# A change to a kernel

A Trainium2 kernel in Tile. Each change is traced through the code before it is run; then its result is given, and at the end why.

## The inputs

From the reference program:

~~~python
D_MODEL = 2048
BATCH = 1
SEQ = 512
DEPTH = 1
N_MIXERS = 2
GRID_W = 64
N_HEADS = 16
HEAD_DIM = D_MODEL // N_HEADS
WIN_H_MAX = 8
WIN_W = 16
CONV_WIDTH = 31
D_FF = 4 * D_MODEL
N_CONV_LAYERS = (DEPTH + N_MIXERS - 1) // N_MIXERS
N_NA_LAYERS = DEPTH // N_MIXERS
NORM_EPS = 1e-5
kernel_name = "hybrid_conformer_natten_encoder"
_drawn_inputs = setup_inputs
def setup_inputs(seed: int = 0) -> dict:
    key = jax.random.key(seed)
    ks = jax.random.split(key, 24)
    def nrm(k, shape, scale):
        return jax.random.normal(k, shape, jnp.float32) * scale
    d = D_MODEL
    return {
        "x": nrm(ks[0], (BATCH, SEQ, d), 1.0),
        "norm_mix_g": 1.0 + nrm(ks[1], (DEPTH, d), 0.02),
        "norm_ffn_g": 1.0 + nrm(ks[2], (DEPTH, d), 0.02),
        "final_norm_g": 1.0 + nrm(ks[3], (d,), 0.02),
        "conv_w_pw1": nrm(ks[4], (N_CONV_LAYERS, d, 2 * d), d ** -0.5),
        "conv_b_pw1": nrm(ks[5], (N_CONV_LAYERS, 2 * d), 0.02),
        "conv_w_dw": nrm(ks[6], (N_CONV_LAYERS, CONV_WIDTH, d), CONV_WIDTH ** -0.5),
        "conv_b_dw": nrm(ks[7], (N_CONV_LAYERS, d), 0.02),
        "conv_ln_g": 1.0 + nrm(ks[8], (N_CONV_LAYERS, d), 0.02),
        "conv_ln_b": nrm(ks[9], (N_CONV_LAYERS, d), 0.02),
        "conv_w_pw2": nrm(ks[10], (N_CONV_LAYERS, d, d), d ** -0.5),
        "conv_b_pw2": nrm(ks[11], (N_CONV_LAYERS, d), 0.02),
        "na_w_qkv": nrm(ks[12], (N_NA_LAYERS, d, 3 * d), d ** -0.5),
        "na_b_qkv": nrm(ks[13], (N_NA_LAYERS, 3 * d), 0.02),
        "na_rpb": nrm(ks[14], (N_NA_LAYERS, N_HEADS, 2 * WIN_H_MAX - 1, 2 * WIN_W - 1), 0.1),
        "na_w_o": nrm(ks[15], (N_NA_LAYERS, d, d), d ** -0.5),
        "na_b_o": nrm(ks[16], (N_NA_LAYERS, d), 0.02),
        "ffn_w_up": nrm(ks[17], (DEPTH, d, D_FF), d ** -0.5),
        "ffn_w_down": nrm(ks[18], (DEPTH, D_FF, d), D_FF ** -0.5),
    }
def setup_inputs(seed=0):
    import zlib
    import numpy as np
    out = dict(_drawn_inputs(seed))
    spreads = {}
    factors = {'norm_mix_g': 4.394,
     'norm_ffn_g': 3.32,
     'final_norm_g': 8.683,
     'conv_b_pw1': 4.394,
     'conv_ln_g': 4.199,
     'conv_ln_b': 4.88,
     'conv_b_pw2': 3.203,
     'conv_b_dw': 7.13}
    for name, (base, spread) in spreads.items():
        noise = np.random.default_rng([zlib.crc32(name.encode()), seed]).standard_normal(out[name].shape)
        drawn = base * np.exp(spread * noise) if base else spread * noise
        out[name] = __import__('jax').numpy.asarray(drawn.astype(out[name].dtype))
    for name, factor in factors.items():
        out[name] = (out[name] * factor).astype(out[name].dtype)
    return out
~~~

## The kernel

This version passes the check below.

~~~python
from contextlib import ExitStack
import concourse.bass as bass
import concourse.tile as tile
from concourse import mybir
from concourse.masks import make_identity
from concourse._compat import with_exitstack
F32 = mybir.dt.float32
F32R = mybir.dt.float32r
AF = mybir.ActivationFunctionType
ALU = mybir.AluOpType
PSUM = bass.MemoryType.PSUM
P = 128
T = 512
D = 2048
DFF = 8192
NK = D // P
CW = 31
HALF = CW // 2
UW = T + CW - 1
EPS = 1e-5
C_GMIX, C_GFFN, C_GFIN, C_BA, C_BG, C_BDW, C_LNG, C_LNB, C_BPW2 = (16 * i for i in range(9))
HT = T // 2
EDGE = HT + 16
WBUFS = 3
FORM_AT = {(0, 2): 6, (1, 0): 7}
FIRST_UNITS = [(u, p) for u in range(2) for p in range(3)] + [(0, 3), (1, 3)]
POOL_TAPS = [5, 5, 6, 5] * 3 + [6, 5, 9]
LAST_POOL, LAST_PE = (7, 9), (7, 8)
PE_TAPS = max(LAST_PE)
SHIFT_FROM = 2
WARM = 8
FIRST_POOL = 8
SUM_AT, SCALE_AT = (0, 15), (1, 13)
PE_AT = (2, 4)
SPLIT_AT = (1, 4)
NEXT_AT = 7
TAIL = (20, 7, 4, 2, 3)
LN_AT = ((0, 2, 2), (0, 3, 0), (0, 3, 1))
UNIT = 256
N_UNITS = DFF // UNIT
FIN_POOL = (4, 8), ()
@with_exitstack
def conformer_layer(ctx: ExitStack, tc: tile.TileContext, xT, vecs, wdw, w1, w2, wupb, wdn, outT):
    nc = tc.nc
    const = ctx.enter_context(tc.tile_pool(name="const", bufs=1))
    acts = ctx.enter_context(tc.tile_pool(name="acts", bufs=1))
    wpool = ctx.enter_context(tc.tile_pool(name="wpool", bufs=WBUFS))
    pp = ctx.enter_context(tc.tile_pool(name="pp", bufs=1, space=PSUM))
    ctx.enter_context(tc.manual_schedule(engines={mybir.EngineType.PE}))
    vec = const.tile([P, 144], F32, name="vec")
    ones = const.tile([P, P], F32, name="ones")
    nc.vector.memset(ones, 1.0)
    ident = const.tile([P, P], F32, name="ident")
    make_identity(nc, ident)
    tiny = const.tile([P, 1], F32, name="tiny")
    nc.scalar.activation(out=tiny, in_=ones[:, 0:1], func=AF.Sigmoid)
    invd = const.tile([P, 2], F32, name="invd")
    nc.vector.memset(invd[:, 0:1], 1.0 / D)
    nc.vector.memset(invd[:, 1:2], -1.0 / D)
    nmean = const.tile([P, P], F32, name="nmean")
    nc.vector.memset(nmean, -1.0 / P)
    mhalf = const.tile([P, 4], F32, name="mhalf")
    nc.vector.memset(mhalf, -0.5)
    slots = [acts.tile([P, 7, T], F32R, name=f"slot{i}") for i in range(5)]
    def hl(k):
        return tuple(slots[n // 7][:, n % 7, :] for n in (2 * k, 2 * k + 1))
    def col(base, k):
        return vec[:, base + k : base + k + 1]
    pieces = []
    w1v = w1.rearrange("(k p) (s c) -> p s k c", p=P, s=2)
    for k in range(0, NK, 2):
        pieces.append((w1v[:, :, k : k + 2, 0 : 2 * P], [P, 2, 2, 2 * P]))
    for j in range(2, NK):
        for k in range(0, NK, 4):
            pieces.append((w1v[:, :, k : k + 4, j * P : (j + 1) * P], [P, 2, 4, P]))
    n_p1 = len(pieces)
    def wide(w, r0, c0):
        pieces.append((w[r0 : r0 + 2 * P, c0 : c0 + 512].rearrange("(k p) c -> p k c", p=P), [P, 2, 512]))
    for g in range(4):
        for k in range(0, NK, 2):
            wide(w2, k * P, g * 512)
    BLOCKS = [P, 2, 4, P]
    piece_of = {}
    def up_piece(u, p):
        piece_of[u, p] = len(pieces)
        pieces.append((wupb[u, p], BLOCKS))
    def down_pieces(units):
        for g in range(4):
            for u in units:
                wide(wdn, u * UNIT, g * 512)
    jobs = [("up", FIRST_UNITS)]
    for u in range(2, N_UNITS):
        jobs.append(("up", [(u, p) for p in range(4)]))
        if u % 2 == 0 and 2 <= u < N_UNITS - 2:
            jobs.append(("down", (u - 2, u - 1)))
    jobs.append(("down", tuple(range(N_UNITS - 4, N_UNITS))))
    for kind, what in jobs:
        if kind == "up":
            for u, p in what:
                up_piece(u, p)
        else:
            down_pieces(what)
    raws, prepped = {}, {}
    state = {"raw": 0, "prep": 0}
    def fetch(upto):
        while state["raw"] < min(upto, len(pieces)):
            i = state["raw"]
            src, shape = pieces[i]
            r = wtile(i, "wr", F32)
            if i < n_p1:
                for s in range(2):
                    nc.sync.dma_start(out=r[:, s], in_=src[:, s])
            elif shape is BLOCKS:
                nc.sync.dma_start(out=r.rearrange("p a b c -> p (a b c)"), in_=src)
            else:
                nc.sync.dma_start(out=r, in_=src)
            raws[i] = r
            state["raw"] += 1
    def home(i, tag):
        if i == n_p1 and tag != "wr":
            return ph1, tag, 1
        if (i < n_p1 and i % 4 == 3) or i == n_p1 + 4:
            return ph1, tag + "4", 1
        return wpool, tag, WBUFS
    def wtile(i, tag, dtype, shape=None):
        pool, tag, bufs = home(i, tag)
        return pool.tile(shape or pieces[i][1], dtype, tag=tag, name=f"{tag}{i}", bufs=bufs)
    def split_hi(i):
        r = raws[i]
        if i == len(pieces) - 1:
            prepped[i] = slots[1][:, 0:2], slots[1][:, 2:4]
        else:
            prepped[i] = wtile(i, "wh", F32R), wtile(i, "wl", F32R)
        nc.scalar.copy(out=prepped[i][0], in_=r)
    def split_lo(i, eng):
        r = raws.pop(i)
        hi, lo = prepped[i]
        eng.tensor_tensor(out=lo, in0=r, in1=hi.bitcast(F32), op=ALU.subtract)
    def split_blocks(i):
        r = raws.pop(i)
        s = wpool.tile(BLOCKS, F32, tag="ws", name=f"ws{i}", bufs=2)
        hr, hs = (wpool.tile([P, 2, n, P], F32R, tag="wh", name=f"wh{i}_{n}", bufs=WBUFS) for n in (3, 4))
        lr, ls = (wpool.tile([P, 2, n, P], F32R, tag="wl", name=f"wl{i}_{n}", bufs=WBUFS) for n in (3, 4))
        prepped[i] = (hr, lr), (hs, ls)
        nc.scalar.copy(out=hr, in_=r[:, :, 1:4])
        nc.vector.tensor_tensor(
            out=s[:, :, 0:2], in0=r[:, :, 1:3], in1=r[:, :, 0:1].to_broadcast([P, 2, 2, P]), op=ALU.add
        )
        nc.vector.tensor_add(out=s[:, :, 2], in0=s[:, :, 0], in1=r[:, :, 2])
        nc.vector.tensor_add(out=s[:, :, 3], in0=s[:, :, 2], in1=r[:, :, 3])
        nc.vector.tensor_tensor(out=lr, in0=r[:, :, 1:4], in1=hr.bitcast(F32), op=ALU.subtract)
        nc.scalar.copy(out=hs, in_=s)
        nc.vector.tensor_tensor(out=ls, in0=s, in1=hs.bitcast(F32), op=ALU.subtract)
    def prep(upto):
        fetch(upto + 2)
        while state["prep"] < min(upto, len(pieces)):
            i = state["prep"]
            state["prep"] += 1
            if pieces[i][1] is BLOCKS:
                split_blocks(i)
                continue
            split_hi(i)
            split_lo(i, nc.gpsimd if FIRST_POOL <= i < n_p1 else nc.vector)
    def mm3(out, wh, wl, xh, xl, start, stop, **kw):
        nc.tensor.matmul(out, lhsT=wh, rhs=xh, start=start, stop=False, **kw)
        nc.tensor.matmul(out, lhsT=wh, rhs=xl, start=False, stop=False, **kw)
        nc.tensor.matmul(out, lhsT=wl, rhs=xh, start=False, stop=stop, **kw)
    banks_of = {"mm": 4, "x": 3, "y": 1}
    def bank(tag, name):
        return pp.tile([P, T], F32, tag=tag, name=name, bufs=banks_of[tag])
    def diag(r, name, pool):
        n = r.shape[1]
        tag, bufs = ("diag", 2) if pool is ph1 else ("z", 3)
        dg = pool.tile([P, 4, P], F32, tag=tag, name=f"dg_{name}", bufs=bufs)[:, 0:n]
        nc.vector.tensor_tensor(
            out=dg,
            in0=ident[:, None, :].to_broadcast([P, n, P]),
            in1=r[:, :, None].to_broadcast([P, n, P]),
            op=ALU.mult,
        )
        return dg
    def spread(dg, out, start=True):
        nc.tensor.matmul(
            out, lhsT=ones, rhs=dg.rearrange("p a b -> p (a b)"), start=start, stop=True, skip_group_check=True
        )
        return out
    def colsum(b, c0, parts, t0, n, first, last, neg=0):
        for i, part in enumerate(parts):
            for t in range(n):
                nc.tensor.matmul(
                    b[:, c0 + t : c0 + t + 1],
                    lhsT=part[:, t0 + t * P : t0 + (t + 1) * P],
                    rhs=invd[:, neg : neg + 1],
                    start=first and i == 0 and t == 0,
                    stop=last and i == len(parts) - 1,
                    skip_group_check=True,
                )
    def rms_scale(b, name, pool, n=4):
        ms = pool.tile([P, n], F32, tag=f"ms{n}", name=f"ms_{name}", bufs=2)
        nc.vector.tensor_scalar_add(out=ms, in0=b[:, 0:n], scalar1=EPS)
        r = pool.tile([P, n], F32, tag=f"rr{n}", name=f"rr_{name}", bufs=2)
        nc.gpsimd.tensor_tensor(out=r, in0=ms, in1=mhalf[:, 0:n], op=ALU.pow)
        return diag(r, name, pool)
    p1 = ExitStack()
    ph1 = p1.enter_context(tc.tile_pool(name="ph1", bufs=2, reuse_waits="tile"))
    warm = bank("y", "warm")
    for _ in range(WARM):
        nc.tensor.matmul(warm[:, 0:P], lhsT=ones, rhs=ones, start=True, stop=True)
    xg = [ph1.tile([P, 4, T], F32, tag=f"v{g}", name=f"x{g}", bufs=1) for g in range(4)]
    def load_x(k, n=1):
        nc.sync.dma_start(
            out=xg[k // 4][:, k % 4 : k % 4 + n, :],
            in_=xT[k * P : (k + n) * P].rearrange("(k p) t -> p k t", p=P),
        )
    nc.scalar.dma_start(out=vec, in_=vecs)
    for i in range(8):
        raws[i] = wtile(i, "wr", F32)
        prepped[i] = wtile(i, "wh", F32R), wtile(i, "wl", F32R)
        if i < 2:
            for kk in range(2):
                load_x(2 * i + kk)
                nc.sync.dma_start(out=raws[i][:, :, kk], in_=pieces[i][0][:, :, kk])
        else:
            for s in range(2):
                nc.sync.dma_start(out=raws[i][:, s], in_=pieces[i][0][:, s])
            load_x(2 * i, 2)
    state["raw"] = state["prep"] = 8
    wd = ph1.tile([P, NK, CW], F32, name="wd", bufs=1)
    nc.sync.dma_start(out=wd, in_=wdw)
    ubuf = [ph1.tile([P, UW], F32, tag=f"u{i}", name=f"u{i}", bufs=1) for i in range(3)]
    for u in ubuf:
        nc.gpsimd.memset(u[:, 0:HALF], 0.0)
        nc.gpsimd.memset(u[:, HALF + T : UW], 0.0)
    def x_of(k):
        return xg[k // 4][:, k % 4, :]
    def split_scaled(k, src, g):
        hi, lo = hl(k)
        nc.scalar.activation(out=hi, in_=src, func=AF.Copy, scale=g)
        nc.vector.scalar_tensor_tensor(
            out=lo, in0=src, scalar=g, in1=hi.bitcast(F32), op0=ALU.mult, op1=ALU.subtract
        )
        return hi, lo
    ah, al = [None] * NK, [None] * NK
    ssp = bank("x", "ssx")
    ss = ph1.tile([P, T], F32, tag="S", name="ss", bufs=1)
    sqx = {}
    def square_x(k):
        sqx[k] = ph1.tile([P, T], F32, tag=("sq", "vt")[len(sqx) % 2], name=f"sqx{k}")
        nc.scalar.activation(out=sqx[k], in_=x_of(k), func=AF.Square)
    def add_x(k):
        if k == 0:
            nc.vector.tensor_copy(out=ssp, in_=sqx[k])
        else:
            nc.vector.tensor_add(out=ss if k == NK - 1 else ssp, in0=sqx[k], in1=ssp)
    ordered = {mybir.EngineType.DVE, mybir.EngineType.Activation, mybir.EngineType.Pool}
    with tc.manual_schedule(engines=ordered):
        for k in range(NK):
            ah[k], al[k] = split_scaled(k, x_of(k), col(C_GMIX, k))
            i, kk = divmod(k, 2)
            if i < 2 or kk == 0:
                part = slice(kk, kk + 1 + (i > 1))
                r, (hi, lo) = raws[i][:, :, part], prepped[i]
                nc.scalar.copy(out=hi[:, :, part], in_=r)
                nc.vector.tensor_tensor(
                    out=lo[:, :, part], in0=r, in1=hi[:, :, part].bitcast(F32), op=ALU.subtract
                )
            square_x(k)
            if k:
                add_x(k - 1)
        add_x(NK - 1)
    for i in range(8):
        raws.pop(i)
    def pw1(j, t0=0, n=T, more=False, hooks=None):
        pa, pg = bank("mm", f"pa{j}_{t0}")[:, 0:n], bank("mm", f"pg{j}_{t0}")[:, 0:n]
        for k in range(0, NK, 4):
            i = 4 * j + k // 4
            prep(min(i + 4, n_p1))
            wh, wl = prepped[i] if more else prepped.pop(i)
            for kk in range(4):
                if hooks and k + kk in hooks:
                    hooks[k + kk]()
                xh, xl = ah[k + kk][:, t0 : t0 + n], al[k + kk][:, t0 : t0 + n]
                for s, b in ((0, pa), (1, pg)):
                    mm3(b, wh[:, s, kk], wl[:, s, kk], xh, xl, k + kk == 0, k + kk == NK - 1)
        return pa, pg
    def first_pairs(hooks):
        banks = [[bank("mm", f"p{a}{j}") for a in "ag"] for j in range(2)]
        steps = [(j, k) for k in range(12) for j in range(2)] + [(j, k) for j in range(2) for k in range(12, NK)]
        for j, k in steps:
            if k % 4 == 0 and k >= 4:
                prep(8 + k // 4 - (1 - j if k < 12 else 0))
            if (j, k) in hooks:
                hooks[j, k]()
            wh, wl = prepped[k // 2]
            c = slice(j * P, (j + 1) * P)
            for w, x, stop in ((wh, ah[k], False), (wh, al[k], False), (wl, ah[k], k == NK - 1)):
                for s in range(2):
                    nc.tensor.matmul(
                        banks[j][s], lhsT=w[:, s, k % 2, c], rhs=x, start=k == 0 and x is ah[k] and w is wh, stop=stop
                    )
        for i in range(8):
            prepped.pop(i)
        return banks
    vg = [None] * 4
    box = {}
    def glu(j, pa, pg, t0=0):
        n = pa.shape[1]
        r = box["rmix"][:, t0 : t0 + n]
        tg = ph1.tile([P, T], F32, tag="tg", name=f"tg{j}_{t0}", bufs=1)[:, 0:n]
        nc.vector.tensor_mul(out=tg, in0=pg, in1=r)
        nc.scalar.activation(out=tg, in_=tg, func=AF.Sigmoid, bias=col(C_BG, j))
        ta = ph1.tile([P, T], F32, tag="ta", name=f"ta{j}_{t0}", bufs=1)[:, 0:n]
        nc.vector.tensor_mul(out=ta, in0=pa, in1=r)
        nc.vector.scalar_tensor_tensor(
            out=ubuf[j % 3][:, HALF + t0 : HALF + t0 + n],
            in0=ta,
            scalar=col(C_BA, j),
            in1=tg,
            op0=ALU.add,
            op1=ALU.mult,
        )
    def conv_parts(j, npool, t0=0, n=T, npe=0):
        u = ubuf[j % 3][:, t0 : t0 + n + CW - 1]
        vt = ph1.tile([P, T], F32, tag="vt", name=f"vt{j}_{t0}")[:, 0:n]
        if t0 == 0:
            box["chain"] = [bank("x", f"acc{j}_{i}") for i in range(2)]
        chain = [b[:, t0 : t0 + n] for b in box["chain"]]
        end = CW - npe
        pc = []
        def on_pool(c):
            pm = ph1.tile([P, T], F32, tag="pm", name=f"pm{j}_{t0}_{c}", bufs=3)[:, 0:n]
            if c == 0:
                nc.scalar.activation(
                    out=pm, in_=u[:, 0:n], func=AF.Identity, scale=wd[:, j, 0:1], bias=col(C_BDW, j)
                )
                pc.append(pm)
                return
            nc.scalar.activation(out=pm, in_=u[:, c : c + n], func=AF.Copy, scale=wd[:, j, c : c + 1])
            pn = ph1.tile([P, T], F32, tag="pc", name=f"pc{j}_{t0}_{c}")[:, 0:n]
            nc.gpsimd.tensor_add(out=pn, in0=pc[-1], in1=pm)
            pc.append(pn)
        def on_vector(c):
            acc = chain[(c - npool) % 2]
            src = acc
            if c == npool and j >= SHIFT_FROM:
                src = box["kb"][:, t0 : t0 + n]
            elif c < npool + 2:
                w = wd[:, j, c : c + 1]
                if n == T:
                    nc.scalar.activation(out=acc, in_=u[:, c : c + n], func=AF.Copy, scale=w)
                else:
                    nc.vector.tensor_scalar_mul(out=acc, in0=u[:, c : c + n], scalar1=w)
                return
            nc.vector.scalar_tensor_tensor(
                out=acc if c < end - 1 else vt,
                in0=u[:, c : c + n],
                scalar=wd[:, j, c : c + 1],
                in1=src,
                op0=ALU.mult,
                op1=ALU.add,
            )
        def join():
            nc.vector.tensor_add(out=vt, in0=vt, in1=chain[(end - npool) % 2])
        return on_pool, on_vector, join, vt, pc
    def conv(j, npool):
        on_pool, on_vector, join, vt, pc = conv_parts(j, npool)
        for c in range(npool):
            on_pool(c)
        on_vector(npool + 1)
        for c in (npool, *range(npool + 2, CW)):
            on_vector(c)
        join()
        if j % 4 == 0:
            vg[j // 4] = ph1.tile([P, 4, T], F32, tag=f"v{j // 4}", name=f"v{j // 4}", bufs=1)
        nc.gpsimd.tensor_add(out=vg[j // 4][:, j % 4], in0=vt, in1=pc[-1])
    def conv_pe(acce, t0, n, i0, i1, npe):
        u = ubuf[(NK - 1) % 3]
        for i in range(i0, i1):
            c = CW - 1 - i
            nc.tensor.matmul(
                acce[:, t0 : t0 + n],
                lhsT=box["dgw"][:, i],
                rhs=u[:, t0 + c : t0 + c + n],
                start=i == 0,
                stop=i == npe - 1,
                skip_group_check=True,
            )
    def shift():
        box["kb"] = bank("y", "kb")
        nc.tensor.matmul(box["kb"], lhsT=nmean, rhs=vg[0][:, 0, :], start=True, stop=True)
    def sums(j):
        v = vg[j // 4][:, j % 4, :]
        if j < SHIFT_FROM:
            nc.vector.tensor_add(out=v, in0=v, in1=box["kb"])
        sq = ph1.tile([P, T], F32, tag="sq", name=f"sq{j}")
        nc.scalar.activation(out=sq, in_=v, func=AF.Square)
        box[j] = (v, sq)
        if j == NK - 2:
            return
        if j == 0:
            box["S"] = ph1.tile([P, T], F32, tag="S", name="S", bufs=1)
            box["Q"] = ph1.tile([P, T], F32, tag="Q", name="Q", bufs=1)
            nc.gpsimd.tensor_copy(out=box["S"], in_=v)
            nc.gpsimd.tensor_copy(out=box["Q"], in_=sq)
        else:
            nc.gpsimd.tensor_add(out=box["S"], in0=box["S"], in1=v)
            nc.gpsimd.tensor_add(out=box["Q"], in0=box["Q"], in1=sq)
    def x_sum():
        with tc.high_priority():
            b = bank("x", "cs_mix")
            colsum(b, 0, [ss], 0, 4, True, True)
            box["dg"] = rms_scale(b, "mix", ph1)
    def x_scale():
        with tc.high_priority():
            box["rmix"] = ph1.tile([P, T], F32, name="rmix", bufs=1)
            nc.scalar.copy(out=box["rmix"], in_=spread(box["dg"], bank("x", "sp_mix")))
    held = first_pairs({SUM_AT: x_sum, SCALE_AT: x_scale})
    for j in range(2):
        glu(j, *held[j])
    conv(0, POOL_TAPS[0])
    for j in range(2, NK - 1):
        banks = pw1(j)
        glu(j, *banks)
        if j == 3:
            shift()
            for i in range(2):
                sums(i)
        if j >= 2:
            conv(j - 1, POOL_TAPS[j - 1])
            if j >= 3:
                sums(j - 1)
        if j == NK - 3:
            box["dgw"] = ph1.tile([P, PE_TAPS, P], F32, tag="xn", name="dgw", bufs=1)
            for i in range(PE_TAPS):
                c = CW - 1 - i
                nc.scalar.activation(out=box["dgw"][:, i], in_=ident, func=AF.Copy, scale=wd[:, NK - 1, c : c + 1])
    last = NK - 1
    halves = (slice(0, HT), slice(HT, T))
    banks_a = pw1(last, 0, EDGE, more=True)
    fetch(n_p1 + 5)
    state["prep"] = n_p1 + 5
    split_hi(n_p1)
    split_lo(n_p1, nc.vector)
    glu(last, *banks_a)
    conv(last - 1, POOL_TAPS[last - 1])
    sums(last - 1)
    banks_b = pw1(last, HT, HT)
    S, Q = box["S"], box["Q"]
    sqlast = ph1.tile([P, T], F32, tag="sq", name="sqlast")
    vlast = vg[last // 4][:, last % 4]
    mus = ph1.tile([P, T], F32, name="mus", bufs=1)
    sh, sl = zip(*(hl(k) for k in range(NK)))
    st = [{}, {}]
    def ln_sums(h):
        t0 = HT * h
        colsum(cols, 4 * h, [S, box[last - 1][0]], t0, 2, h == 0, False, 1)
        colsum(cols, 4 * h + 2, [Q, box[last - 1][1]], t0, 2, False, False)
    def ln_last(h):
        t0 = HT * h
        colsum(cols, 4 * h, [vlast], t0, 2, False, True, 1)
        colsum(cols, 4 * h + 2, [sqlast], t0, 2, False, True)
    def ln_square(h):
        nc.scalar.activation(out=sqlast[:, halves[h]], in_=vlast[:, halves[h]], func=AF.Square)
    def ln_diag_mean(h):
        st[h]["dm"] = diag(cols[:, 4 * h : 4 * h + 2], f"mu{h}", ph1)
    def ln_mean(h):
        b = rstd[:, 0:HT]
        spread(st[h]["dm"], b, h == 1)
        nc.scalar.copy(out=mus[:, halves[h]], in_=b)
    def ln_m2(h):
        st[h]["m2"] = ph1.tile([P, 2], F32, name=f"m2{h}", bufs=1)
        nc.scalar.activation(out=st[h]["m2"], in_=cols[:, 4 * h : 4 * h + 2], func=AF.Square)
    def ln_var(h):
        st[h]["var"] = ph1.tile([P, 2], F32, name=f"var{h}", bufs=1)
        nc.vector.tensor_sub(out=st[h]["var"], in0=cols[:, 4 * h + 2 : 4 * h + 4], in1=st[h]["m2"])
    def ln_guard(h):
        v = st[h]["var"]
        nc.vector.tensor_scalar(out=v, in0=v, scalar1=0.0, scalar2=EPS, op0=ALU.max, op1=ALU.add)
    def ln_power(h):
        st[h]["r"] = ph1.tile([P, 2], F32, name=f"lnr{h}", bufs=1)
        nc.gpsimd.tensor_tensor(out=st[h]["r"], in0=st[h]["var"], in1=mhalf[:, 0:2], op=ALU.pow)
    def ln_diag_scale(h):
        st[h]["dr"] = diag(st[h]["r"], f"lnr{h}", ph1)
    def ln_scale(h):
        spread(st[h]["dr"], scale_of[h], h == 1)
    tmp = {}
    def ln_a(k, h):
        t = ph1.tile([P, T], F32, tag=("pc", "tg")[k % 2], name=f"lt{k}_{h}", bufs=2 - k % 2)[:, 0:HT]
        nc.gpsimd.tensor_add(out=t, in0=vg[k // 4][:, k % 4, halves[h]], in1=mus[:, halves[h]])
        tmp["t", k, h] = t
    def ln_b(k, h):
        t = ph1.tile([P, T], F32, tag=("vt", "ta")[k % 2], name=f"lu{k}_{h}", bufs=2 - k % 2)[:, 0:HT]
        nc.vector.tensor_mul(out=t, in0=tmp["t", k, h], in1=scale_of[h])
        s = ph1.tile([P, HT], F32, tag="ls", name=f"ls{k}_{h}")
        nc.scalar.activation(out=s, in_=t, func=AF.Silu, scale=col(C_LNG, k), bias=col(C_LNB, k))
        nc.scalar.copy(out=sh[k][:, halves[h]], in_=s)
        tmp["s", k, h] = s
    def ln_c(k, h):
        nc.vector.tensor_sub(
            out=sl[k][:, halves[h]], in0=tmp["s", k, h], in1=sh[k][:, halves[h]].bitcast(F32)
        )
    def ln(k):
        t = ph1.tile([P, T], F32, tag="pc", name=f"lt{k}")
        nc.gpsimd.tensor_add(out=t, in0=vg[k // 4][:, k % 4], in1=mus)
        t2 = ph1.tile([P, T], F32, tag="vt", name=f"lu{k}")
        for h in range(2):
            nc.vector.tensor_mul(out=t2[:, halves[h]], in0=t[:, halves[h]], in1=scale_of[h])
        s = ph1.tile([P, T], F32, tag="pm", name=f"ls{k}", bufs=3)
        nc.scalar.activation(out=s, in_=t2, func=AF.Silu, scale=col(C_LNG, k), bias=col(C_LNB, k))
        nc.scalar.copy(out=sh[k], in_=s)
        nc.vector.tensor_sub(out=sl[k], in0=s, in1=sh[k].bitcast(F32))
    with tc.manual_schedule(engines=ordered):
        acc0, rstd = bank("mm", "acce0"), bank("x", "acce1")
        npool, npe = LAST_POOL[0], LAST_PE[0]
        on_pool, on_vector, join, vt, pc = conv_parts(last, npool, 0, HT, npe)
        npool1, npe1 = LAST_POOL[1], LAST_PE[1]
        on_pool1, on_vector1, join1, vt1, pc1 = conv_parts(last, npool1, HT, HT, npe1)
        taps = list(range(npool1, CW - npe1))
        def some(n):
            for _ in range(n):
                if taps:
                    on_vector1(taps.pop(0))
        for c in range(npool):
            on_pool(c)
            if c in SPLIT_AT:
                split_hi(n_p1 + 1 + SPLIT_AT.index(c))
        for c in range(npool, TAIL[0]):
            on_vector(c)
        conv_pe(acc0, 0, HT, 0, npe, npe)
        glu(last, *(b[:, EDGE - HT : HT] for b in banks_b), EDGE)
        some(1)
        cols = bank("y", "cols")
        scale_of = cols[:, HT:T], rstd[:, HT:T]
        ln_sums(0)
        conv_pe(rstd, HT, HT, 0, PE_AT[0], npe1)
        for c in range(TAIL[0], CW - npe - 2):
            on_vector(c)
        v = vlast[:, halves[0]]
        nc.vector.tensor_add(out=v, in0=pc[-1], in1=acc0[:, halves[0]])
        for c in range(CW - npe - 2, CW - npe):
            on_vector(c)
        join()
        nc.vector.tensor_add(out=v, in0=v, in1=vt)
        for c in range(5):
            on_pool1(c)
            if c == 2:
                split_hi(n_p1 + 3)
        ln_square(0)
        for c in range(5, TAIL[1]):
            on_pool1(c)
        some(TAIL[2])
        ln_last(0)
        conv_pe(rstd, HT, HT, PE_AT[0], PE_AT[1], npe1)
        ln_m2(0)
        ln_diag_mean(0)
        ln_var(0)
        ln_guard(0)
        ln_power(0)
        some(3)
        ln_mean(0)
        nc.scalar.activation(out=tiny, in_=ones[:, 0:1], func=AF.Silu)
        ln_diag_scale(0)
        ln_scale(0)
        conv_pe(rstd, HT, HT, PE_AT[1], npe1, npe1)
        ln_a(0, 0)
        ln_a(1, 0)
        for c in range(TAIL[1], npool1):
            on_pool1(c)
        some(TAIL[3])
        for k in range(0, 8, 2):
            if k < 6:
                ln_a(k + 2, 0)
                ln_a(k + 3, 0)
            ln_b(k, 0)
            ln_b(k + 1, 0)
            if k == 0:
                ln_sums(1)
            if k == 2:
                v = vlast[:, halves[1]]
                nc.vector.tensor_add(out=v, in0=pc1[-1], in1=rstd[:, halves[1]])
                some(99)
                ln_c(k, 0)
                join1()
                nc.vector.tensor_add(out=v, in0=v, in1=vt1)
                ln_square(1)
                ln_c(k + 1, 0)
            else:
                some(TAIL[4])
                ln_c(k, 0)
                ln_c(k + 1, 0)
            if k < 4:
                split_lo(n_p1 + 1 + k // 2, nc.vector)
        split_lo(n_p1 + 3, nc.gpsimd)
    def second_sums():
        ln_last(1)
        with tc.manual_schedule(engines=ordered):
            ln_m2(1)
            ln_diag_mean(1)
            ln_var(1)
            ln_guard(1)
            ln_power(1)
            ln_diag_scale(1)
    def second_mean():
        ln_mean(1)
    def second_scale():
        ln_scale(1)
        with tc.manual_schedule(engines=ordered):
            ln_a(0, 1)
            for k in range(8):
                if k < 7:
                    ln_a(k + 1, 1)
                ln_b(k, 1)
                if k:
                    ln_c(k - 1, 1)
                if k == NEXT_AT:
                    split_hi(n_p1 + 4)
                    split_lo(n_p1 + 4, nc.gpsimd)
            ln_c(7, 1)
        for k in range(8, NK):
            ln(k)
        p1.close()
    ng = {"n": 0}
    pi = {"i": n_p1}
    def group(nk, rows_hi, rows_lo, hooks=None, split=0):
        n = ng["n"]
        ng["n"] += 1
        banks = box["banks"] = [bank("mm" if n % 2 == 0 else "xxxy"[m], f"g{n}_{m}") for m in range(4)]
        i0 = pi["i"]
        pi["i"] += nk // 2
        spans = [(h * HT, HT, p) for h in range(2) for p in range(split)]
        spans += [(0, T, p) for p in range(split, nk // 2)]
        for t0, w, p in spans:
            prep(i0 + p + 3 if t0 or w == T else min(i0 + p + 3, i0 + split))
            wh, wl = prepped[i0 + p]
            tok = slice(t0, t0 + w)
            order = [(kk, m) for kk in range(2) for m in range(4)]
            if w < T:
                order = [(kk, m) for m in range(4) for kk in range(2)]
            for kk, m in order:
                if hooks and kk == 0 and (t0, p, m) in hooks:
                    hooks[t0, p, m]()
                k = 2 * p + kk
                c = slice(m * P, (m + 1) * P)
                mm3(
                    banks[m][:, tok],
                    wh[:, kk, c],
                    wl[:, kk, c],
                    rows_hi[k][:, tok],
                    rows_lo[k][:, tok],
                    k == 0 and t0 == 0,
                    k == nk - 1,
                    skip_group_check=split > 0,
                )
        return banks
    OF_RAW = ((3, 3, 0), (6, 0, 0), (4, 1, 0))
    OF_SUM = ((0, 3, 1), (2, 2, 1), (1, 1, 1), (5, 2, 0))
    T4_OF, blocks_of = [], {}
    def pair_operand(kt):
        if kt < 3:
            return ph2.tile([P, 7, 2, HT], F32R, tag=f"T{kt}", name=f"T{kt}", bufs=1)
        return slots[kt - 3].rearrange("p a (h t) -> p a h t", h=2)
    def form(kt, b):
        t1, t2, t3, t4, b11, b12, b21, b22 = (b[:, i] for i in range(8))
        nc.vector.tensor_sub(out=t3, in0=b12, in1=b22)
        nc.vector.tensor_sub(out=t1, in0=b22, in1=b21)
        nc.vector.scalar_tensor_tensor(out=t2, in0=t3, scalar=-1.0, in1=b21, op0=ALU.mult, op1=ALU.subtract)
        nc.vector.tensor_add(out=t4, in0=t2, in1=b11)
    def place(kt, b):
        o = pair_operand(kt)
        nc.scalar.copy(out=o[:, :, 0], in_=b[:, 0:7])
        nc.vector.tensor_tensor(out=o[:, :, 1], in0=b[:, 0:7], in1=o[:, :, 0].bitcast(F32), op=ALU.subtract)
        assert len(T4_OF) == kt
        T4_OF.append(o)
    hT = []
    Q2 = None
    for g in range(4):
        hooks = {}
        if g == 0:
            hooks = dict(zip(LN_AT, (second_sums, second_mean, second_scale)))
        if g == 3:
            hooks = {(0, 2 + 2 * i, 0): (lambda kt: lambda: place(kt, blocks_of[kt]))(3 + i) for i in range(3)}
        banks = group(NK, sh, sl, hooks, split=4 if g == 0 else 0)
        if g == 0:
            ph2 = ctx.enter_context(tc.tile_pool(name="ph2", bufs=2, reuse_waits="tile"))
            for i in range(4):
                t = ph2.tile([P, 4, T], F32, tag=f"h{i}", name=f"h{i}", bufs=1)
                nc.sync.dma_start(out=t, in_=xT[i * 4 * P : (i + 1) * 4 * P].rearrange("(k p) t -> p k t", p=P))
                hT.append(t)
            Q2 = ph2.tile([P, T], F32, tag="Q2", name="Q2", bufs=1)
        for m in range(4):
            k = 4 * g + m
            h = hT[g][:, m, :]
            nc.vector.scalar_tensor_tensor(
                out=h, in0=banks[m], scalar=col(C_BPW2, k), in1=h, op0=ALU.add, op1=ALU.add
            )
            if m % 2 == 0:
                blocks = ph2.tile([P, 8, HT], F32, tag="z", name=f"blocks{k // 2}", bufs=3)
            at = 4 + m % 2 * 2
            nc.scalar.activation(
                out=blocks[:, at : at + 2].rearrange("p a b -> p (a b)"), in_=h, func=AF.Copy, scale=col(C_GFFN, k)
            )
            sq = ph2.tile([P, T], F32, tag="W", name=f"sqh{k}", bufs=1)
            nc.scalar.activation(out=sq, in_=h, func=AF.Square)
            if k == 0:
                nc.gpsimd.tensor_copy(out=Q2, in_=sq)
            else:
                nc.gpsimd.tensor_add(out=Q2, in0=Q2, in1=sq)
            if m % 2:
                blocks_of[k // 2] = blocks
                if g < 3:
                    form(k // 2, blocks)
                if k // 2 < 3:
                    place(k // 2, blocks)
    def ffn_sum(b):
        colsum(b, 0, [Q2], 0, 4, False, True)
        box["dg"] = rms_scale(b, "ffn", ph2)
    def ffn_scale():
        r2 = box["r2"] = ph2.tile([P, T], F32, tag="Q2", name="r2", bufs=1)
        nc.scalar.copy(out=r2, in_=spread(box["dg"], bank("mm", "sp_ffn")))
    z_of = {}
    unit_banks = {}
    def up(parts):
        for u, p in parts:
            if u not in unit_banks:
                n = ng["n"]
                ng["n"] += 1
                unit_banks[u] = [bank("mm" if n % 2 == 0 else "xxxy"[m], f"u{u}_{m}") for m in range(4)]
            banks = unit_banks[u]
            i = pi["i"]
            pi["i"] += 1
            assert i == piece_of[u, p]
            prep(i + 2)
            if len(T4_OF) < 8 and (u, p) in FORM_AT:
                kt = FORM_AT[u, p]
                form(kt, blocks_of[kt])
                place(kt, blocks_of[kt])
            if (u, p) == FIRST_UNITS[-2]:
                ffn_sum(unit_banks[1][0][:, HT:T])
            for (wh, wl), of in zip(prepped.pop(i), (OF_RAW, OF_SUM)):
                for kk in range(2):
                    kt = 2 * p + kk
                    for b, (x, q, half) in enumerate(of):
                        out = banks[q][:, half * HT : half * HT + HT]
                        xh, xl = T4_OF[kt][:, x, 0], T4_OF[kt][:, x, 1]
                        first = kt == 0 and (of is OF_RAW or (q, half) == (2, 1))
                        mm3(out, wh[:, kk, b], wl[:, kk, b], xh, xl, first, kt == 7, skip_group_check=True)
                if (u, p) == FIRST_UNITS[-1] and of is OF_RAW:
                    ffn_scale()
                    activate(0, box["c0"])
            if p == 3:
                c = combine(u, unit_banks.pop(u))
                if u:
                    activate(u, c)
                else:
                    box["c0"] = c
    def combine(u, banks):
        def two(b):
            return b.rearrange("p (a t) -> p a t", a=2)
        c = ph2.tile([P, 6, HT], F32, tag="W", name=f"c{u}", bufs=1)
        q1 = c[:, 0]
        def bc(a):
            return a[:, None, :].to_broadcast([P, 2, HT])
        nc.scalar.copy(out=q1, in_=banks[0][:, 0:HT])
        nc.vector.tensor_tensor(out=c[:, 2:6:2], in0=two(banks[1]), in1=bc(q1), op=ALU.add)
        nc.vector.tensor_tensor(out=c[:, 3:6:2], in0=two(banks[2]), in1=bc(c[:, 4]), op=ALU.add)
        nc.vector.tensor_tensor(out=c[:, 0:2], in0=two(banks[3]), in1=bc(c[:, 5]), op=ALU.subtract)
        nc.vector.tensor_sub(out=c[:, 3], in0=c[:, 3], in1=banks[3][:, HT:T])
        return c
    def activate(u, c):
        t = c[:, 0:4].rearrange("p (m a) t -> p m (a t)", m=2)
        nc.vector.scalar_tensor_tensor(
            out=t, in0=t, scalar=0.0, in1=box["r2"][:, None, :].to_broadcast([P, 2, T]), op0=ALU.max, op1=ALU.mult
        )
        nc.scalar.activation(out=t, in_=t, func=AF.Square)
        if u == N_UNITS - 1:
            zh, zl = slots[0][:, 0:2], slots[0][:, 2:4]
        else:
            z = ph2.tile([P, 2, 2, T], F32R, tag="z", name=f"z{u}", bufs=3)
            zh, zl = z[:, 0], z[:, 1]
        nc.scalar.copy(out=zh, in_=t)
        nc.vector.tensor_sub(out=zl, in0=t, in1=zh.bitcast(F32))
        z_of[u] = [(zh[:, m], zl[:, m]) for m in range(2)]
    Q3 = None
    for kind, what in jobs[:-1]:
        if kind == "up":
            up(what)
            continue
        zh, zl = zip(*(t for u in what for t in z_of[u]))
        for g in range(4):
            banks = group(2 * len(what), zh, zl)
            for m in range(4):
                h = hT[g][:, m, :]
                nc.vector.tensor_add(out=h, in0=h, in1=banks[m])
    last_units = jobs[-1][1]
    zh, zl = zip(*(t for u in last_units for t in z_of[u]))
    kc = len(zh)
    Q3 = ph2.tile([P, T], F32, tag="Q2", name="Q3", bufs=1)
    sqo = [ph2.tile([P, 7, T], F32, tag=f"T{i}", name=f"sqo{i}", bufs=1) for i in range(3)]
    def sq_of(k):
        return sqo[k // 7][:, k % 7, :]
    for g in range(3):
        banks = group(kc, zh, zl)
        for m in range(4):
            k = 4 * g + m
            h = hT[g][:, m, :]
            nc.vector.tensor_add(out=h, in0=h, in1=banks[m])
            sq = sq_of(k)
            nc.scalar.activation(out=sq, in_=h, func=AF.Square)
            nc.scalar.activation(out=h, in_=h, func=AF.Copy, scale=col(C_GFIN, k))
            if k == 0:
                nc.vector.tensor_copy(out=Q3, in_=sq)
            else:
                nc.vector.tensor_add(out=Q3, in0=Q3, in1=sq)
    sqs = [sq_of(12 + m) for m in range(4)]
    def finish(t0):
        tok = slice(t0, t0 + HT)
        with tc.manual_schedule(engines=ordered):
            for m in range(4):
                h = hT[3][:, m, tok]
                nc.vector.tensor_add(out=h, in0=h, in1=box["banks"][m][:, tok])
                nc.scalar.activation(out=sqs[m][:, tok], in_=h, func=AF.Square)
                if t0 == 0 and m:
                    nc.vector.tensor_add(out=Q3[:, tok], in0=Q3[:, tok], in1=sqs[m - 1][:, tok])
            if t0 == 0:
                nc.vector.tensor_add(out=Q3[:, tok], in0=Q3[:, tok], in1=sqs[3][:, tok])
            for m in range(4):
                h = hT[3][:, m, tok]
                nc.scalar.activation(out=h, in_=h, func=AF.Copy, scale=col(C_GFIN, 12 + m))
    def fin_sum(t0=0):
        if t0 == 0:
            b = bank("mm", "cs_fin0")
            colsum(b, 0, [Q3], t0, 2, True, True)
        else:
            b = box["csb"]
            colsum(b, 0, sqs, t0, 2, False, True)
        with tc.manual_schedule(engines=ordered):
            box["dg"] = rms_scale(b, f"fin{t0}", ph2, 2)
    def fin_head():
        box["csb"] = bank("mm", "cs_finb")
        colsum(box["csb"], 0, [Q3], HT, 2, True, False)
    def fin_scale(t0=0):
        tok = slice(t0, t0 + HT)
        rf = spread(box["dg"], bank("mm", f"sp_fin{t0}")[:, 0:HT])
        rfs = ph2.tile([P, T], F32, tag="W", name=f"rfs{t0}", bufs=1)[:, 0:HT]
        with tc.manual_schedule(engines=ordered):
            if FIN_POOL[t0 > 0]:
                nc.scalar.copy(out=rfs, in_=rf)
            for i, (g, m, n) in enumerate(fin_parts):
                h2 = hT[g][:, m : m + n, tok]
                if i in FIN_POOL[t0 > 0]:
                    nc.gpsimd.tensor_mul(out=h2, in0=h2, in1=rfs[:, None, :].to_broadcast([P, n, HT]))
                else:
                    nc.vector.tensor_mul(out=h2, in0=h2, in1=rf[:, None, :].to_broadcast([P, n, HT]))
        for g, m, n in fin_parts:
            k = 4 * g + m
            nc.sync.dma_start(
                out=outT[k * P : (k + n) * P, tok].rearrange("(k p) t -> p k t", p=P),
                in_=hT[g][:, m : m + n, tok],
            )
    fin_parts = [(0, 0, 1), (0, 1, 1)] + [(i // 2, i % 2 * 2, 2) for i in range(1, 8)]
    group(
        kc,
        zh,
        zl,
        {(HT, 0, 0): lambda: finish(0), (HT, 0, 3): fin_sum, (HT, 1, 2): fin_scale, (HT, 3, 0): fin_head},
        split=kc // 2,
    )
    finish(HT)
    fin_sum(HT)
    fin_scale(HT)
def kernel(**inputs):
    import numpy as np
    import concourse.bacc as bacc
    from concourse.bass_utils import run_bass_kernel_spmd
    a = {k: np.asarray(v) for k, v in inputs.items()}
    def cols(v):
        return v.reshape(-1, P).T
    def blocks(w):
        w = w.reshape(4, 2, 2, P, N_UNITS, 2, P)
        w = np.stack([w[:, :, 1, :, :, 0], w[:, :, 0, :, :, 0], w[:, :, 1, :, :, 1], w[:, :, 0, :, :, 1]], axis=4)
        return np.ascontiguousarray(w.transpose(3, 0, 2, 1, 4, 5)).reshape(N_UNITS, 4, P, 8 * P)
    arrays = {
        "xT": np.ascontiguousarray(a["x"][0].T),
        "vecs": np.ascontiguousarray(
            np.concatenate(
                [
                    cols(a["norm_mix_g"][0]),
                    cols(a["norm_ffn_g"][0]),
                    cols(a["final_norm_g"]),
                    cols(a["conv_b_pw1"][0]),
                    cols(a["conv_b_dw"][0]),
                    cols(a["conv_ln_g"][0]),
                    cols(a["conv_ln_b"][0]),
                    cols(a["conv_b_pw2"][0]),
                ],
                axis=1,
            )
        ),
        "wdw": np.ascontiguousarray(a["conv_w_dw"][0].reshape(CW, NK, P).transpose(2, 1, 0)),
        "w1": np.ascontiguousarray(a["conv_w_pw1"][0]),
        "w2": np.ascontiguousarray(a["conv_w_pw2"][0]),
        "wupb": blocks(a["ffn_w_up"][0]),
        "wdn": np.ascontiguousarray(a["ffn_w_down"][0]),
    }
    nc = bacc.Bacc("TRN2", target_bir_lowering=False, num_devices=1, dynamic_dma_scratch_size=1024)
    args = [
        nc.dram_tensor(n, v.shape, mybir.dt.from_np(v.dtype), kind="ExternalInput").ap() for n, v in arrays.items()
    ]
    out = nc.dram_tensor("outT", (D, T), F32, kind="ExternalOutput").ap()
    with tile.TileContext(nc, schedule_with_timeline_sim=True) as tc:
        conformer_layer(tc, *args, out)
    r = run_bass_kernel_spmd(nc, [arrays], core_ids=[0])
    return np.ascontiguousarray(r.results[0]["outT"].T)[None]
~~~

## The check

Each version is built for the chip and then run in the instruction-level simulator with its race detector on. The run must end, and the outputs must be finite and agree with the reference within bounds. A version can fail by a data race, a semaphore race, a deadlock, NaN or inf, wrong values, a read of memory that it has not written, or a refusal by the build. The simulator fills memory that was never written with NaN and refuses most reads of bytes that still belong to an earlier tile. Tile gives a tile its slot at its first write; tiles of one tag take their slots in the order in which the code first writes them, while other ready work may be reordered; a deadlock over slots is found when the kernel is built.

## Change 1, to the kernel above

~~~diff
--- before.py
+++ after.py
@@ -25,17 +25,17 @@
 FORM_AT = {(0, 2): 6, (1, 0): 7}
 FIRST_UNITS = [(u, p) for u in range(2) for p in range(3)] + [(0, 3), (1, 3)]
 POOL_TAPS = [5, 5, 6, 5] * 3 + [6, 5, 9]
-LAST_POOL, LAST_PE = (7, 9), (7, 8)
+LAST_POOL, LAST_PE = (7, 7), (7, 12)
 PE_TAPS = max(LAST_PE)
 SHIFT_FROM = 2
 WARM = 8
 FIRST_POOL = 8
 SUM_AT, SCALE_AT = (0, 15), (1, 13)
-PE_AT = (2, 4)
+PE_AT = 5
 SPLIT_AT = (1, 4)
 NEXT_AT = 7
-TAIL = (20, 7, 4, 2, 3)
-LN_AT = ((0, 2, 2), (0, 3, 0), (0, 3, 1))
+LN_AT = ((0, 1, 0), (0, 2, 0), (0, 3, 0))
+LN_FIRST = 6
 UNIT = 256
 N_UNITS = DFF // UNIT
 FIN_POOL = (4, 8), ()
@@ -309,11 +309,10 @@
         tg = ph1.tile([P, T], F32, tag="tg", name=f"tg{j}_{t0}", bufs=1)[:, 0:n]
         nc.vector.tensor_mul(out=tg, in0=pg, in1=r)
         nc.scalar.activation(out=tg, in_=tg, func=AF.Sigmoid, bias=col(C_BG, j))
-        ta = ph1.tile([P, T], F32, tag="ta", name=f"ta{j}_{t0}", bufs=1)[:, 0:n]
-        nc.vector.tensor_mul(out=ta, in0=pa, in1=r)
+        nc.vector.tensor_mul(out=pa, in0=pa, in1=r)
         nc.vector.scalar_tensor_tensor(
             out=ubuf[j % 3][:, HALF + t0 : HALF + t0 + n],
-            in0=ta,
+            in0=pa,
             scalar=col(C_BA, j),
             in1=tg,
             op0=ALU.add,
@@ -373,7 +372,7 @@
         if j % 4 == 0:
             vg[j // 4] = ph1.tile([P, 4, T], F32, tag=f"v{j // 4}", name=f"v{j // 4}", bufs=1)
         nc.gpsimd.tensor_add(out=vg[j // 4][:, j % 4], in0=vt, in1=pc[-1])
-    def conv_pe(acce, t0, n, i0, i1, npe):
+    def conv_pe(acce, t0, n, i0, i1, npe, start=True):
         u = ubuf[(NK - 1) % 3]
         for i in range(i0, i1):
             c = CW - 1 - i
@@ -381,7 +380,7 @@
                 acce[:, t0 : t0 + n],
                 lhsT=box["dgw"][:, i],
                 rhs=u[:, t0 + c : t0 + c + n],
-                start=i == 0,
+                start=start and i == 0,
                 stop=i == npe - 1,
                 skip_group_check=True,
             )
@@ -465,7 +464,7 @@
         st[h]["dm"] = diag(cols[:, 4 * h : 4 * h + 2], f"mu{h}", ph1)
     def ln_mean(h):
         b = rstd[:, 0:HT]
-        spread(st[h]["dm"], b, h == 1)
+        spread(st[h]["dm"], b)
         nc.scalar.copy(out=mus[:, halves[h]], in_=b)
     def ln_m2(h):
         st[h]["m2"] = ph1.tile([P, 2], F32, name=f"m2{h}", bufs=1)
@@ -509,100 +508,94 @@
         nc.scalar.activation(out=s, in_=t2, func=AF.Silu, scale=col(C_LNG, k), bias=col(C_LNB, k))
         nc.scalar.copy(out=sh[k], in_=s)
         nc.vector.tensor_sub(out=sl[k], in0=s, in1=sh[k].bitcast(F32))
+    def ln_step(k, h, n=8):
+        if k + 2 < n:
+            ln_a(k + 2, h)
+        ln_b(k, h)
     with tc.manual_schedule(engines=ordered):
-        acc0, rstd = bank("mm", "acce0"), bank("x", "acce1")
+        acc0 = bank("mm", "acce0")
         npool, npe = LAST_POOL[0], LAST_PE[0]
         on_pool, on_vector, join, vt, pc = conv_parts(last, npool, 0, HT, npe)
-        npool1, npe1 = LAST_POOL[1], LAST_PE[1]
-        on_pool1, on_vector1, join1, vt1, pc1 = conv_parts(last, npool1, HT, HT, npe1)
-        taps = list(range(npool1, CW - npe1))
-        def some(n):
-            for _ in range(n):
-                if taps:
-                    on_vector1(taps.pop(0))
         for c in range(npool):
             on_pool(c)
             if c in SPLIT_AT:
                 split_hi(n_p1 + 1 + SPLIT_AT.index(c))
-        for c in range(npool, TAIL[0]):
-            on_vector(c)
         conv_pe(acc0, 0, HT, 0, npe, npe)
-        glu(last, *(b[:, EDGE - HT : HT] for b in banks_b), EDGE)
-        some(1)
-        cols = bank("y", "cols")
+        cols, rstd = bank("y", "cols"), bank("x", "acce1")
         scale_of = cols[:, HT:T], rstd[:, HT:T]
         ln_sums(0)
-        conv_pe(rstd, HT, HT, 0, PE_AT[0], npe1)
-        for c in range(TAIL[0], CW - npe - 2):
+        for c in range(npool, CW - npe):
             on_vector(c)
+        join()
         v = vlast[:, halves[0]]
         nc.vector.tensor_add(out=v, in0=pc[-1], in1=acc0[:, halves[0]])
-        for c in range(CW - npe - 2, CW - npe):
-            on_vector(c)
-        join()
         nc.vector.tensor_add(out=v, in0=v, in1=vt)
-        for c in range(5):
-            on_pool1(c)
-            if c == 2:
-                split_hi(n_p1 + 3)
         ln_square(0)
-        for c in range(5, TAIL[1]):
-            on_pool1(c)
-        some(TAIL[2])
         ln_last(0)
-        conv_pe(rstd, HT, HT, PE_AT[0], PE_AT[1], npe1)
+        glu(last, *(b[:, EDGE - HT : HT] for b in banks_b), EDGE)
+        npool1, npe1 = LAST_POOL[1], LAST_PE[1]
+        on_pool1, on_vector1, join1, vt1, pc1 = conv_parts(last, npool1, HT, HT, npe1)
+        taps, pool_taps = list(range(npool1, CW - npe1)), list(range(npool1))
+        def some(n, on=on_vector1, of=taps):
+            for _ in range(n):
+                if of:
+                    on(of.pop(0))
+        def some_pool(n):
+            some(n, on_pool1, pool_taps)
         ln_m2(0)
         ln_diag_mean(0)
         ln_var(0)
         ln_guard(0)
         ln_power(0)
-        some(3)
+        nc.scalar.activation(out=tiny, in_=ones[:, 0:1], func=AF.Silu)
         ln_mean(0)
-        nc.scalar.activation(out=tiny, in_=ones[:, 0:1], func=AF.Silu)
+        some(2)
         ln_diag_scale(0)
         ln_scale(0)
-        conv_pe(rstd, HT, HT, PE_AT[1], npe1, npe1)
+        conv_pe(rstd, HT, HT, 0, PE_AT, npe1, False)
         ln_a(0, 0)
         ln_a(1, 0)
-        for c in range(TAIL[1], npool1):
-            on_pool1(c)
-        some(TAIL[3])
-        for k in range(0, 8, 2):
-            if k < 6:
-                ln_a(k + 2, 0)
-                ln_a(k + 3, 0)
-            ln_b(k, 0)
-            ln_b(k + 1, 0)
-            if k == 0:
-                ln_sums(1)
+        some_pool(2)
+        some(1)
+        ln_step(0, 0)
+        some(1)
+        split_lo(n_p1 + 1, nc.vector)
+        for k in range(1, LN_FIRST):
+            some_pool(1 + (k < 3))
+            ln_step(k, 0)
+            some(1 + (k < 3))
+            ln_c(k - 1, 0)
             if k == 2:
-                v = vlast[:, halves[1]]
-                nc.vector.tensor_add(out=v, in0=pc1[-1], in1=rstd[:, halves[1]])
-                some(99)
-                ln_c(k, 0)
-                join1()
-                nc.vector.tensor_add(out=v, in0=v, in1=vt1)
-                ln_square(1)
-                ln_c(k + 1, 0)
-            else:
-                some(TAIL[4])
-                ln_c(k, 0)
-                ln_c(k + 1, 0)
-            if k < 4:
-                split_lo(n_p1 + 1 + k // 2, nc.vector)
-        split_lo(n_p1 + 3, nc.gpsimd)
+                split_lo(n_p1 + 2, nc.vector)
+            if k == 3:
+                split_hi(n_p1 + 3)
+        some_pool(99)
+        some(99)
+        ln_c(LN_FIRST - 1, 0)
+        join1()
+        v1 = vlast[:, halves[1]]
+        nc.vector.tensor_add(out=v1, in0=pc1[-1], in1=rstd[:, halves[1]])
+        nc.vector.tensor_add(out=v1, in0=v1, in1=vt1)
+        ln_square(1)
+    def second_taps():
+        conv_pe(rstd, HT, HT, PE_AT, npe1, npe1, False)
+        ln_sums(1)
     def second_sums():
         ln_last(1)
         with tc.manual_schedule(engines=ordered):
+            ln_step(LN_FIRST, 0)
+            split_lo(n_p1 + 3, nc.vector)
             ln_m2(1)
             ln_diag_mean(1)
             ln_var(1)
             ln_guard(1)
             ln_power(1)
+            ln_c(LN_FIRST, 0)
+            ln_step(LN_FIRST + 1, 0)
             ln_diag_scale(1)
-    def second_mean():
+            ln_c(LN_FIRST + 1, 0)
+    def second_scale():
         ln_mean(1)
-    def second_scale():
         ln_scale(1)
         with tc.manual_schedule(engines=ordered):
             ln_a(0, 1)
@@ -676,7 +669,7 @@
     for g in range(4):
         hooks = {}
         if g == 0:
-            hooks = dict(zip(LN_AT, (second_sums, second_mean, second_scale)))
+            hooks = dict(zip(LN_AT, (second_taps, second_sums, second_scale)))
         if g == 3:
             hooks = {(0, 2 + 2 * i, 0): (lambda kt: lambda: place(kt, blocks_of[kt]))(3 + i) for i in range(3)}
         banks = group(NK, sh, sl, hooks, split=4 if g == 0 else 0)
~~~

### Trace

1. The diff, in order.
 - Constants: `LAST_POOL, LAST_PE = (7, 7), (7, 12)`, so `PE_TAPS` goes from 8 to 12 and `dgw` becomes [128, 12, 128]. `PE_AT = 5`, `TAIL` goes, `LN_AT` changes, `LN_FIRST = 6` is new.
 - `glu`: the tile `ta` is dropped and the product is written back into the PSUM bank `pa`.
 - `conv_pe`: gains `start=True`, combined with `i == 0`.
 - `ln_mean`: `spread` always starts, on `rstd[:, 0:HT]` (tag "x").
 - `ln_step`: new helper calling `ln_a` and `ln_b` (tags "pc", "tg", "vt", "ta", "ls").
 - Tail block: reordered. `cols` (tag "y") and `rstd` (tag "x") are named before the vector taps; the half-1 taps move after the half-0 statistics.
 - Hooks: `second_taps` holds PE taps 5 to 11 and `ln_sums(1)`; `second_sums` and `second_scale` are regrouped.

2. `glu`: `nc.vector.tensor_mul(out=pa, in0=pa, in1=r)` has one PSUM input, one SBUF input and a 4-byte PSUM output. The Trainium skill's PSUM page allows VectorE one PSUM tensor input and fp32 writes. The next instruction reads `pa` from PSUM and `tg` from SBUF, again one PSUM input. For the last block `pa` is `b[:, 16:256]`, 240 columns, matching `t0 = EDGE = 272`. Legal.

3. Size of `dgw`: 12 × 128 × 4 = 6144 bytes against 4096, so 2 KiB more. `ta` remains a tag through `ln_b` for odd k. The growth is small and the total cannot be formed from unpadded sizes alone; no finding.

4. Written-bits in `rstd`. `ln_mean(0)` starts on columns 0:256, which clears the whole bank's bits. `conv_pe(rstd, HT, HT, 0, PE_AT, npe1, False)` then has `start` false at i = 0, finds clear bits on 256:512, overwrites, and taps 1 to 4 add. In `cols`, `ln_sums(0)` starts once; columns 4:8 and 256:512 find clear bits later. The flags are sound.

5. Does the "pc" tag (2 buffers) jam? The first writes are lt0, pn1, lt2, pn2, pn3, pn4, pn5, lt4, pn6, lt6. pn2 reads pn1 and needs lt2's slot, so Pool waits for `ln_b(2)` on VectorE. Before that, VectorE runs `ln_b(1)`, some taps and `ln_c(0)`, which need lt1 and ScalarE's work for k = 0, all earlier. lt2 precedes pn2 on Pool. ScalarE's pm5 waits for pn2, but the multiply of `ln_b(2)` does not wait for pm5. pn6 similarly waits for `ln_b(4)`, whose lt4 is already written. No cycle here.

6. Half-1 tap counts. `taps` is 7 to 18, twelve entries: `some(2)`, 1, 1, then 2, 2, 1, 1, 1 is eleven, and `some(99)` does c = 18, which writes `vt1`. `pool_taps` 0 to 6: 2, 2, 2, 1. PE taps i = 0..11 cover c = 30 down to 19. All 31 taps are covered on paper.

7. Where are PE taps 5 to 11 relative to their reader? The tail issues `conv_pe(..., 0, PE_AT, ...)`, so i = 0..4. Then `nc.vector.tensor_add(out=v1, in0=pc1[-1], in1=rstd[:, halves[1]])` is traced inside the tail. `second_taps`, with i = 5..11, is only called as a hook of `group` at (0, 1, 0), after the tail. Dependencies follow code order, so the add reads five taps and the later seven only wait for that read. c = 25 down to 19 never reach `v1`: channels 1920 to 2047, tokens 256 to 511 lose 7 of 31 taps. `ln_scale(1)` later overwrites those columns. That is a value fault, if the kernel runs at all.

8. Tag "y" has one buffer: `banks_of = {"mm": 4, "x": 3, "y": 1}`. Its tiles up to `cols` are, in order, `warm`, `kb` (from `shift()` at j = 3), then `cols`. Who reads `kb` last? In `on_vector`, `if c == npool and j >= SHIFT_FROM: src = box["kb"][:, t0 : t0 + n]`. With j = 15 this happens at c = 7 for half 0 and again at c = 7 for half 1. The half-1 read occurs at the first `some(...)`.

9. When is `cols` first written? By `ln_sums(0)` on TensorE, directly after `conv_pe(acc0, ...)`. The slot is given at that write, and it needs `kb` released, which depends on all accessors of `kb`, the half-1 read included. Before the change, `for c in range(npool, TAIL[0]): on_vector(c)`, the `glu` and `some(1)` all stood before `cols = bank("y", "cols")`, so both `kb` reads came first. The change removes that arrangement.

10. Can the half-1 read still happen while `cols` waits? VectorE runs in code order inside `with tc.manual_schedule(engines=ordered)`. Its sequence is: half-0 taps 7 to 23 (c = 7 reads `kb`, no need of `cols`), `join()`, the two adds into `v`, `glu`, then `ln_diag_mean(0)`, `ln_var(0)`, `ln_guard(0)`, and only then `some(2)`, whose first tap is c = 7 of half 1.
 `ln_diag_mean(0)` is `diag(cols[:, 0:2], ...)`, a VectorE `tensor_tensor` reading `cols`. It needs `ln_sums(0)` and `ln_last(0)`.
 TensorE is also under `manual_schedule`, so it stands at `ln_sums(0)`.

11. The cycle: `ln_sums(0)` needs the "y" bank; the bank needs `kb`'s last read, in `some(2)`; `some(2)` stands behind `ln_diag_mean(0)` on VectorE; that needs `ln_sums(0)`. Could another engine take the tap? For c == npool the code goes to `nc.vector.scalar_tensor_tensor`, fixed to VectorE. Could VectorE pass over the diagonal? The order is manual for DVE. Could the first write of `cols` be another instruction? `ln_sums(0)` is the first user. Nothing breaks the cycle, on any schedule.

12. Remaining places. Tag "x": the half-0 chain banks are written first, `rstd` by `ln_mean(0)` is the third and conv 14's two are released earlier; no jam. `split_lo(n_p1 + 3, nc.vector)` in `second_sums` at (0, 2, 0) precedes its matmuls at p = 3; `split_hi(n_p1 + 3)` is at k = 3. Rows 6 and 7 of `sh`, `sl` are produced at (0, 2, 0) and used from p = 3. Those close.

13. Two faults stand. Step 7's missing taps would give finite wrong values, but only in a run that proceeds. Step 11's slot cycle on the single "y" bank exists in the scheduled order and is met while the kernel is being built, before any value is computed. Forecast: deadlock over the slot of `cols` held by `kb`.

Verdict before the run: it deadlocks (chance of passing: 2 in 100).

### Result

The version deadlocked.

~~~text
DeadlockException: Deadlock detected!
Tile wr69_3517 (needed by I-3518, InstDMACopy from kernel.py::116) is waiting for a slot of tag 'wr' of pool 'wpool' (bufs=3); all of that tag's slots are held by wr65_3003, wr66_3105, wr67_3107.
Tile cols_3328 (needed by I-3330, InstMatmult from kernel.py::190) is waiting for a slot of tag 'y' of pool 'pp' (bufs=1); all of that tag's slots are held by kb_883.
If the tiles on a line above must be live at the same time, raise bufs= for their tag or give some of them another tag.
  line 903, in kernel: with tile.TileContext(nc, schedule_with_timeline_sim=True) as tc:
~~~

## Trying a fix

Step 11 found this fault: `cols_3328`, needed by matmul I-3330, waits for the one bank of tag 'y' held by `kb_883`, while `wr69_3517` only queues behind. Step 7's missing PE taps are mended too, since that add reads `rstd` too early.

~~~diff
--- before.py
+++ after.py
@@ -522,8 +522,11 @@
                 split_hi(n_p1 + 1 + SPLIT_AT.index(c))
         conv_pe(acc0, 0, HT, 0, npe, npe)
+        on_vector(npool)
+        nc.vector.tensor_copy(out=box["chain"][0][:, HT:T], in_=box["kb"][:, HT:T])
+        box["kb"] = box["chain"][0]
         cols, rstd = bank("y", "cols"), bank("x", "acce1")
         scale_of = cols[:, HT:T], rstd[:, HT:T]
         ln_sums(0)
-        for c in range(npool, CW - npe):
+        for c in range(npool + 1, CW - npe):
             on_vector(c)
         join()
@@ -574,10 +577,11 @@
         ln_c(LN_FIRST - 1, 0)
         join1()
-        v1 = vlast[:, halves[1]]
-        nc.vector.tensor_add(out=v1, in0=pc1[-1], in1=rstd[:, halves[1]])
-        nc.vector.tensor_add(out=v1, in0=v1, in1=vt1)
-        ln_square(1)
     def second_taps():
         conv_pe(rstd, HT, HT, PE_AT, npe1, npe1, False)
+        with tc.manual_schedule(engines=ordered):
+            v1 = vlast[:, halves[1]]
+            nc.vector.tensor_add(out=v1, in0=pc1[-1], in1=rstd[:, halves[1]])
+            nc.vector.tensor_add(out=v1, in0=v1, in1=vt1)
+            ln_square(1)
         ln_sums(1)
     def second_sums():
~~~

The half-1 shift moves into columns 256 to 511 of the first chain bank, whose own first tap then adds onto it in place, so `kb` is free before `cols` is written. The add into `v1` now follows PE tap 11. New risk: `pn6` of tag "pc" and `vt1` live longer, yet `lt6` and `lu6` each find the other buffer of their tag. No tile is added; an unseen slot wait is the main doubt. Chance of passing: 88 in 100.

The patched version passed the check.

The run confirms that with `kb` copied out before `cols` is written, the build finds no slot cycle and the values agree; it was a simulator run, not a chip run. The patch cures the fault and otherwise keeps the new order. It gives up a little: `ln_sums(0)` now waits for one tap and a copy on VectorE. By the code, moving `glu` and the first half-1 tap ahead of it would also take the `kb` read out of the cycle; that was not run. The `second_taps` hunk was not tested alone.

## Why change 1 failed

A tile in a one-buffer tag gets its slot at its first write, once every access of the previous tile is done; `banks_of` gives `y` one buffer. With VectorE's order fixed by `tc.manual_schedule(engines=ordered)`, no such access may stand behind a reader of the new tile. In the first kernel `some(1)` stood before `cols = bank("y", "cols")`, which protected the bank.

On a chip. The build stops while the instructions are being ordered, so no program exists and nothing reaches a chip.

The trace in hindsight. The forecast was right. Steps 8 to 11 decided it, and they hold: the message bears out the slot wait, and the patched version, which takes the last `kb` read out of the cycle, builds.

Step 7's second fault did not show in the failing run, since the build stopped first. The patched version mends it together with the first, by tracing the add into `v1` after PE tap 11, so no run tested it alone; it rests on the code.

The closings of steps 5 and 12 on tags `pc` and `x` were not tested by the failing run. The patched version builds with the same order of first writes in `pc` and with `rstd` still first written by `ln_mean(0)`, which agrees with them.

To carry over. When a change moves the first write of a tile in a one-buffer tag earlier, or an access of the tag's previous tile later, list every access of the previous tile. Check that none of them depends on an instruction that needs the new tile, or stands behind one on an engine under `manual_schedule`.
